# A change to a kernel

A Trainium2 kernel in Tile. Each change is traced through the code before it is run; then its result is given, and at the end why.

## The inputs

From the reference program:

~~~python
D_MODEL = 1024
BATCH = 1
SEQ = 1024
DEPTH = 1
DEC_BATCH = 8
DEC_SEQ = 16
PAST_LEN = 512
CHUNK = 64
MIX_WIDTH = D_MODEL
DN_WIDTH = MIX_WIDTH // 2
DN_HEADS = 4
DN_HEAD_DIM = DN_WIDTH // DN_HEADS
CONV_WIDTH = 4
CONV_CH = 3 * DN_WIDTH
POOL_WIDTH = MIX_WIDTH - DN_WIDTH
POOL_WINDOWS = (2, 4, 8, 16)
POOL_GROUPS = len(POOL_WINDOWS)
POOL_GROUP_DIM = POOL_WIDTH // POOL_GROUPS
POOL_HIST = max(POOL_WINDOWS) - 1
D_FF = 2816
N_IN = 4 * DN_WIDTH + 2 * DN_HEADS + POOL_WIDTH
EPS = 1e-6
kernel_name = "hybrid_deltanet_pool_macaron_step"
_drawn_inputs = setup_inputs
def setup_inputs(seed: int = 0) -> dict:
    key = jax.random.key(seed)
    ks = jax.random.split(key, 24)
    f32 = jnp.float32
    nrm = lambda k, shape, s: jax.random.normal(k, shape, f32) * s
    dt = jnp.exp(jax.random.uniform(ks[10], (DEPTH, DN_HEADS), f32, np.log(1e-3), np.log(1e-1)))
    return {
        "x_prompt": nrm(ks[0], (BATCH, SEQ, D_MODEL), 1.0),
        "x_sample": nrm(ks[1], (DEC_BATCH, DEC_SEQ, D_MODEL), 1.0),
        "state_delta": nrm(ks[2], (DEPTH, DEC_BATCH, DN_HEADS, DN_HEAD_DIM, DN_HEAD_DIM), 0.05),
        "state_conv": nrm(ks[3], (DEPTH, DEC_BATCH, CONV_WIDTH - 1, CONV_CH), 1.0),
        "state_pool": nrm(ks[4], (DEPTH, DEC_BATCH, POOL_HIST, POOL_WIDTH), 1.0),
        "norm_ffn1": 1.0 + nrm(ks[5], (DEPTH, D_MODEL), 0.02),
        "w_ffn1_gate": nrm(ks[6], (DEPTH, D_MODEL, D_FF), D_MODEL ** -0.5),
        "w_ffn1_up": nrm(ks[7], (DEPTH, D_MODEL, D_FF), D_MODEL ** -0.5),
        "w_ffn1_down": nrm(ks[8], (DEPTH, D_FF, D_MODEL), D_FF ** -0.5),
        "norm_mix": 1.0 + nrm(ks[9], (DEPTH, D_MODEL), 0.02),
        "w_in": nrm(ks[11], (DEPTH, D_MODEL, N_IN), D_MODEL ** -0.5),
        "conv_w": nrm(ks[12], (DEPTH, CONV_WIDTH, CONV_CH), CONV_WIDTH ** -0.5),
        "a_log": jnp.log(jax.random.uniform(ks[13], (DEPTH, DN_HEADS), f32, 1.0, 16.0)),
        "dt_bias": dt + jnp.log(-jnp.expm1(-dt)),
        "o_norm": 1.0 + nrm(ks[14], (DEPTH, DN_HEAD_DIM), 0.02),
        "w_pool": nrm(ks[15], (DEPTH, POOL_GROUPS, POOL_GROUP_DIM, POOL_GROUP_DIM), POOL_GROUP_DIM ** -0.5),
        "pool_scale": 1.0 + nrm(ks[16], (DEPTH, POOL_WIDTH), 0.02),
        "w_out": nrm(ks[17], (DEPTH, MIX_WIDTH, D_MODEL), MIX_WIDTH ** -0.5),
        "norm_ffn2": 1.0 + nrm(ks[18], (DEPTH, D_MODEL), 0.02),
        "w_ffn2_gate": nrm(ks[19], (DEPTH, D_MODEL, D_FF), D_MODEL ** -0.5),
        "w_ffn2_up": nrm(ks[20], (DEPTH, D_MODEL, D_FF), D_MODEL ** -0.5),
        "w_ffn2_down": nrm(ks[21], (DEPTH, D_FF, D_MODEL), D_FF ** -0.5),
        "norm_final": 1.0 + nrm(ks[22], (D_MODEL,), 0.02),
    }
def setup_inputs(seed=0):
    import zlib
    import numpy as np
    out = dict(_drawn_inputs(seed))
    spreads = {}
    factors = {'norm_ffn1': 4.562,
     'o_norm': 8.0,
     'pool_scale': 5.667,
     'norm_ffn2': 8.0,
     'norm_final': 2.812}
    for name, (base, spread) in spreads.items():
        noise = np.random.default_rng([zlib.crc32(name.encode()), seed]).standard_normal(out[name].shape)
        drawn = base * np.exp(spread * noise) if base else spread * noise
        out[name] = __import__('jax').numpy.asarray(drawn.astype(out[name].dtype))
    for name, factor in factors.items():
        out[name] = (out[name] * factor).astype(out[name].dtype)
    return out
~~~

## The kernel

This version passes the check below. Parts that the changes do not touch are left out, as marked.

~~~python
from contextlib import ExitStack
import concourse.bass as bass
import concourse.tile as tile
from concourse import mybir
from concourse._compat import with_exitstack
F32 = mybir.dt.float32
F32R = mybir.dt.float32r
AF = mybir.ActivationFunctionType
ALU = mybir.AluOpType
AX = mybir.AxisListType
P = 128
PRIO = 0
D = 1024
KT = D // P
DFF = 2816
NF = DFF // P
SEQ = 1024
NB, NS = 8, 16
TOK = SEQ + NB * NS
NH = 4
EPS = 1e-6
CHUNKS = [(0, 512), (512, 320), (832, 320)]
HIST = 15
WINS = (2, 4, 8, 16)
C_ID, C_TRI, C_STRIL, C_TRIS, C_STRILS, C_BLK, C_M16, C_M32, C_M64, C_NBLK, C_LOW, C_LOWS = [i * P for i in range(12)]
C_E16 = 12 * P
C_IND = C_E16 + 16
C_REC = C_IND + 8
C_END = C_REC + 64
@with_exitstack
def trunk(ctx: ExitStack, tc: tile.TileContext, xin, s0, convst, poolst, cm_in, vec_in, small_in,
# ... lines 32 to 34 left out
    V, A, G, T, SY = nc.vector, nc.scalar, nc.gpsimd, nc.tensor, nc.sync
    class Products:
        t = 0.0
        def put(self, r, time):
            self.t += time
        def matmul(self, out, lhs, rhs, **k):
            n = 1
            for d in out.shape[1:]:
                n *= d
            self.put(nc.tensor.matmul(out, lhs, rhs, **k),
                     n / 2400 + .003 if lhs.dtype == F32R else max(n, lhs.shape[-1]) / 600)
        def transpose(self, out, lhs, rhs):
            self.put(nc.tensor.transpose(out, lhs, rhs), out.shape[-1] / 1200)
    T = Products()
    const = ctx.enter_context(tc.tile_pool(name="const", bufs=1, side="left"))
    psum = ctx.enter_context(tc.tile_pool(name="psum", bufs=2, space=bass.MemoryType.PSUM))
    main = ctx.enter_context(tc.tile_pool(name="main", bufs=1, side="left"))
    uid = [0]
    def nm(s):
        uid[0] += 1
        return f"{s}_{uid[0]}"
    def pt(tag, shape=None):
        t = psum.tile([P, 512], F32, tag=tag, name=nm("ps_" + tag))
        return t
    vec = const.tile([P, 32 + 48 + 8 + 1], F32, tag="vec", name="vec")
    SY.dma_start(vec, vec_in)
    ident = const.tile([P, P], F32, tag="ident", name="ident")
    ones = const.tile([P, P], F32, tag="ones", name="ones")
    V.memset(ones, 1.0)
    epst = const.tile([P, 1], F32, tag="epst", name="epst")
# ... lines 65 to 67 left out
    SIZE = {f"A{i}": 2048 for i in range(7)} | {f"B{i}": 2560 for i in range(7)} | {f"R{i}": 1024 for i in range(4)}
    SIZE |= {"Q": 2048} | {f"O{i}": 1024 for i in range(7)}
    SIZE |= {f"x{c}{i}": KT // 2 * n for c, (_, n) in enumerate(CHUNKS) for i in range(2)}
    def region(tag, dt=F32):
        return main.tile([P, SIZE[tag]], dt, tag=tag, name=nm(tag))
    for tag in SIZE:
        region(tag)
    X = [None] * 3
    def x_new(c):
        X[c] = [region(f"x{c}{i}").rearrange("p (k n) -> p k n", k=KT // 2) for i in range(2)]
    def x_dma(c, dram, back=False):
        o, n = CHUNKS[c][0] * KT, KT // 2 * CHUNKS[c][1]
        for i in range(2):
            t, d = X[c][i].rearrange("p k n -> p (k n)"), dram[:, o + i * n:o + (i + 1) * n]
            SY.dma_start(d if back else t, t if back else d)
    def xk(c, k):
        return X[c][k // 4][:, k % 4, :]
    class Slots:
        def __init__(self):
            self.mem, self.n = {}, {}
        def place(self, t, *items):
            o = 0
            for tag, cols, bufs in items:
                for _ in range(bufs):
                    self.mem.setdefault(tag, []).append(t[:, o:o + cols])
                    o += cols
            assert o <= t.shape[-1], (o, items)
        def get(self, tag, *dims, slot=None):
            ring = self.mem[tag]
            if slot is None:
                slot = self.n.get(tag, 0)
                self.n[tag] = slot + 1
            size = 1
            for d in dims:
                size *= d
            t = ring[slot % len(ring)][:, :size]
            if len(dims) == 2:
                t = t.rearrange("p (a b) -> p a b", a=dims[0])
            if len(dims) == 3:
                t = t.rearrange("p (a b c) -> p a b c", a=dims[0], b=dims[1])
            return t
    W = {}
    pending = []
    def pace(ins):
        if pending:
            with tc.issue_after(ins):
                pending.pop(0)()
    def weights(raws, splits):
        W.update(raws=raws, splits=splits, i=0)
    def load_unit(src, e=None):
        i = W["i"]
        W["i"] += 1
        m = src.shape[-1]
        raw = region(W["raws"][i % len(W["raws"])])[:, :m]
        pace(SY.dma_start(raw, src).ins)
        hi, lo = [region(t, F32R)[:, :m] for t in W["splits"][i % len(W["splits"])]]
        A.copy(hi, raw)
        (e or V).tensor_sub(lo, raw, hi.bitcast(F32))
        return [t.rearrange("p (k c) -> p k c", c=P) for t in (hi, lo)]
    def load_mix(src, kind):
        with tc.high_priority(offset=300):
            return load_unit(src, G if kind in "o" else V)
    def mm3(out, whi, wlo, mhi, mlo, start, stop):
        T.matmul(out, whi, mhi, start=start, stop=False)
        T.matmul(out, whi, mlo, start=False, stop=False)
        T.matmul(out, wlo, mhi, start=False, stop=stop)
    def rstd_parts(c, tmp, r, fast=True):
        o, n = CHUNKS[c]
        acc = None
        for k in range(KT):
            s = tmp("nacc" if k == 0 else "nsq")[:, :n]
            A.activation(s, xk(c, k), AF.Square)
            if acc is None:
                acc = s
            else:
                V.tensor_add(acc, acc, s)
        if fast:
            yield
            yield from rstd_rest(n, acc, r)
        else:
            ss = pt("d")[:, :n]
            T.matmul(ss, ones, acc, start=True, stop=True)
            A.activation(r, ss, AF.Sqrt, bias=epst, scale=1.0 / D)
            V.reciprocal(r, r)
    def rstd_rest(n, acc, r):
        at = [min(i, n - P) for i in range(0, n, P)]
# ... lines 154 to 156 left out
        rt = const.tile([P, 4], F32, tag="rt", name=nm("rt"), bufs=3)[:, :len(at)]
# ... lines 158 to 163 left out
        A.copy(r, pr)
    def rstd_of(c, tmp, r, fast):
        for _ in rstd_parts(c, tmp, r, fast):
            pass
        return r
    def scale_split(c, wi, hi, lo):
        for k in range(KT):
            w = vec[:, wi * 8 + k:wi * 8 + k + 1]
            A.mul(hi[k], xk(c, k), w)
            V.scalar_tensor_tensor(lo[k], xk(c, k), w, hi[k].bitcast(F32), ALU.mult, ALU.subtract)
    def h_tiles(c):
        n = CHUNKS[c][1]
        t = [region(f"A{i}", F32R).rearrange("p (k n) -> p k n", n=n) for i in range(4)]
        return [[t[2 * j + k // 4][:, k % 4, :] for k in range(KT)] for j in range(2)]
    PAIRS = ((256, "A", (0, 0)), (320, "B", (1, 2)))
    STEPS = "B11 B21 T2 T1 T3 T4 B22".split()
    def halves(p):
        n, _, cs = PAIRS[p]
        return [[X[c][i][:, :, j * n:(j + 1) * n] if p == 0 else X[c][i] for i in range(2)] for j, c in enumerate(cs)]
    def operands(p, wi, RS):
        n, reg, cs = PAIRS[p]
        ns = Slots()
        op, turn = {}, [0]
        def split(name, src):
            t = region(f"{reg}{STEPS.index(name)}", F32R)[:, :8 * n].rearrange("p (s k n) -> p s k n", s=2, k=4)
            A.copy(t[:, 0], src)
            turn[0] += 1
            e = V if (name in ("B11", "T1") if RS else turn[0] % 2) else G
            e.tensor_sub(t[:, 1], src, t[:, 0].bitcast(F32))
            op[name] = [[t[:, s, k, :] for k in range(4)] for s in range(2)]
        def norm(c):
            m = CHUNKS[c][1]
            r = RS.get(c)
            if r is None:
                if not ns.mem:
                    ns.place(region(f"{reg}6"), ("nacc", 512, 1), ("nsq", 512, 2), ("r", 512, 1))
                r = ns.get("r", m)
                for _ in rstd_parts(c, lambda tag: ns.get(tag, 512), r):
                    yield op
            for k in range(KT):
                V.scalar_tensor_tensor(xk(c, k), xk(c, k), vec[:, wi * 8 + k:wi * 8 + k + 1], r, ALU.mult, ALU.mult)
                if k == 3:
                    yield op
            yield op
        (l1, l2), (r1, r2) = halves(p)
        for c in cs[:1 + p]:
            yield from norm(c)
        split("B11", l1)
        V.tensor_sub(l1, l1, r1)
        yield op
        split("T1", l1)
        yield op
        split("B21", l2)
        V.tensor_sub(r1, r2, r1)
        yield op
        split("B22", r2)
        yield op
        V.scalar_tensor_tensor(r2, l1, -1.0, r2, ALU.mult, ALU.subtract)
        split("T2", r2)
        yield op
        split("T3", r1)
        yield op
        V.scalar_tensor_tensor(l2, r2, -1.0, l2, ALU.mult, ALU.subtract)
        split("T4", l2)
        yield op
    def plain(f, units, cs, H, RS, fs, gk):
        g, u = units
        for c in cs:
            n = CHUNKS[c][1]
            pg, pu = pt("a")[:, :n], pt("b")[:, :n]
            for ps, (whi, wlo) in ((pg, g), (pu, u)):
                for k in range(KT):
                    mm3(ps, whi[:, k, :], wlo[:, k, :], H[c][0][k], H[c][1][k], k == 0, k == KT - 1)
            sg, su, go = fs.get("sg", n), fs.get("su", n), fs.get("go", 2, n)
            V.tensor_mul(sg, pg, RS[c])
            A.activation(sg, sg, AF.Silu)
            V.tensor_mul(su, pu, RS[c])
            V.tensor_mul(sg, sg, su)
            A.copy(go[:, 0], sg)
            G.tensor_sub(go[:, 1], sg, go[:, 0].bitcast(F32))
            SY.dma_start(gk[c][f].rearrange("p (s n) -> p s n", s=2), go.bitcast(F32))
    def gate_up(p, op, fs, wg, wu, gk, beside=lambda f: None):
        n, _, cs = PAIRS[p]
        gs = Slots()
        if p == 0:
            gs.place(region("x00"), ("p1", n, 2), ("c2", n, 2), ("c3", n, 2), ("sum", 512, 1))
            gs.place(region("x01", F32R), ("go", 4 * n, 2))
        else:
            gs.place(region("x10"), ("p1", n, 2), ("c2", n, 2))
            gs.place(region("x11"), ("c3", n, 2), ("sum", 512, 1))
            for i in range(2):
                gs.place(region(f"x2{i}", F32R), ("go", 4 * n, 1))
        for i in range(4):
            gs.place(region(f"R{i}"), ("raw", 1024, 1))
        gs.place(region("Q"), ("raw", 1024, 1), ("s", 512, 2))
        ring = [0]
        def piece(*src, more=None):
            t = region(f"O{ring[0] % 7}", F32R)
            ring[0] += 1
            hi, lo = t[:, :512], t[:, 512:]
            if len(src) == 2:
                t = gs.get("s", 512)
                G.tensor_add(t, *src)
                src = [t]
            src = src[0]
            if more:
                G.tensor_add(more[0], src, more[1])
            A.copy(hi, src)
            V.tensor_sub(lo, src, hi.bitcast(F32))
            return [x.rearrange("p (k c) -> p k c", k=4) for x in (hi, lo)]
        def product(ps, w, name, start=True, stop=True):
            (whi, wlo), (hhi, hlo) = w, op[name]
            for k in range(4):
                T.matmul(ps, whi[:, k, :], hhi[k], start=start and k == 0, stop=False, skip_group_check=True)
                T.matmul(ps, whi[:, k, :], hlo[k], start=False, stop=False, skip_group_check=True)
                T.matmul(ps, wlo[:, k, :], hhi[k], start=False, stop=stop and k == 3, skip_group_check=True)
        def load(f):
            raws = gs.get("raw", 1024), gs.get("raw", 1024)
            SY.dma_start(raws[0], wg[f])
            pace(SY.dma_start(raws[1], wu[f]).ins)
            return [r[:, i * 512:(i + 1) * 512] for r in raws for i in range(2)]
        def early(f):
            g1, g2, u1, u2 = w = load(f)
            be = pt("c")[:, :n]
            sm = gs.get("sum", 512)
            product(be, piece(u1, u2, more=(sm, g1)), "T1")
            c3 = gs.get("c3", n)
            A.mul(c3, be, -1.0)
            return w, c3, sm
        def keep(f, j, go, src):
            A.copy(go[:, 2 * j], src)
            G.tensor_sub(go[:, 2 * j + 1], src, go[:, 2 * j].bitcast(F32))
            d = gk[cs[j]][f].rearrange("p (s n) -> p s n", s=2)
            SY.dma_start(d[:, :, j * n:(j + 1) * n] if p == 0 else d, go[:, 2 * j:2 * j + 2].bitcast(F32))
        def tail(f, u2, al, p1, go):
            product(al, piece(u2), "T4", False, True)
            V.scalar_tensor_tensor(p1, al, -1.0, p1, ALU.mult, ALU.mult)
            keep(f, 0, go, p1)
        last = nxt = None
        for i, f in enumerate(fs):
            al, ga = pt("a")[:, :n], pt("b")[:, :n]
            p1, c2, go = gs.get("p1", n), gs.get("c2", n), gs.get("go", 4, n)
            if i == 0:
                nxt = early(f)
            (g1, g2, u1, u2), c3, sm = nxt
            product(al, piece(g1), "B11", True, True)
            A.copy(p1, al)
            product(ga, piece(g2), "B21")
            V.tensor_add(p1, p1, ga)
            A.activation(p1, p1, AF.Silu)
            if last:
                tail(*last)
            product(al, piece(sm), "T2", False, True)
            V.tensor_sub(c2, al, c3)
            de = pt("d")[:, :n]
            product(de, piece(sm, g2), "B22")
            V.tensor_add(c2, c2, de)
            A.activation(c2, c2, AF.Silu)
            if i + 1 < len(fs):
                nxt = early(fs[i + 1])
            product(al, piece(g1, u1), "T3", False, True)
            V.tensor_sub(c3, c3, al)
            G.tensor_mul(c2, c2, c3)
            keep(f, 1, go, c2)
            last = (f, u2, al, p1, go)
            beside(f)
        tail(*last)
    def down(c, wd, home, beside, done):
        n = CHUNKS[c][1]
        cuts = [(f0, min(8, NF - f0)) for f0 in range(0, NF, 8)]
        beside = iter(beside)
        groups = [(0, 1)] + [(d,) for d in range(2, KT)]
        for ds in groups:
            ps = {d: pt("d")[:, :n] for d in ds}
            for f0, m in cuts:
                for d in ds:
                    whi, wlo = load_unit(wd[d][:, f0 * P:(f0 + m) * P])
                    for i in range(m):
                        f = f0 + i
                        mm3(ps[d], whi[:, i, :], wlo[:, i, :], home[f][:, :n], home[f][:, n:], f == 0, f == NF - 1)
                    next(beside, None)
            for d in ds:
                V.scalar_tensor_tensor(xk(c, d), ps[d], 0.5, xk(c, d), ALU.mult, ALU.add)
                if done:
                    done(d)
        for _ in beside:
            pass
    SPLITS = (("O0", "O1"), ("O2", "O3"), ("O4", "O5"))
    def half_step(wi, wg, wu, gk, early):
        first = wi == 0
        src = xin if first else x_keep
        n, reg, cs = PAIRS[1]
        weights(("R0", "R1", "R2", "R3"), SPLITS)
        fs, ns = Slots(), Slots()
        rows = []
        for i in range(6):
            t = region(f"A{i}", F32R)
            rows += [t[:, j * n:(j + 1) * n] for j in range(6)]
        H = {c: [rows[16 * j + 8 * s:16 * j + 8 * s + 8] for s in range(2)] for j, c in enumerate(cs)}
        fs.place(region("x00"), ("sg", n, 2), ("su", n, 2))
        fs.place(region("x01", F32R), ("go", 2 * n, 2))
        ns.place(region("B6"), ("nacc", 512, 1), ("nsq", 512, 2))
        rq = region("Q")
        RS = {c: rq[:, j * 512:j * 512 + n] for j, c in enumerate(cs)}
        def norm(c):
            rstd_of(c, lambda tag: ns.get(tag, 512), RS[c], True)
        units = []
        for c, w in ((1, wg), (2, wu)):
            if first and c == 1:
                units.append(load_unit(w[0]))
            if first:
                x_new(c)
                x_dma(c, xin)
            scale_split(c, wi, *H[c])
            if not units or c == 2:
                units.append(load_unit(w[0]))
            if first and c == 1:
                SY.dma_start(ident, cm_in[:, :P])
            norm(c)
            if not first:
                x_dma(c, x_keep, True)
        for f in range(early):
            plain(f, units if f == 0 else (load_unit(wg[f]), load_unit(wu[f])), cs, H, RS, fs, gk)
        op = None
        for op in operands(1, wi, RS):
            pass
        nxt = [None, None]
        def beside(f):
            if f == early:
                x_new(0)
                x_dma(0, src)
            if f == early + 1:
                nxt[0] = operands(0, wi, {})
            if f > early:
                nxt[1] = next(nxt[0], nxt[1])
        gate_up(1, op, range(early, NF), wg, wu, gk, beside)
        for op in nxt[0]:
            nxt[1] = op
        fetch(1, gk, "B0", "B1", "B2", "B3", "B4", "B5")
        gate_up(0, nxt[1], range(NF), wg, wu, gk)
        rest()
    def downs(wd, gk, src, done=lambda c: None, after=lambda c: ()):
        weights(("R0", "R1", "O6"), SPLITS)
        x_new(1)
        fetch_x(1, src)
        fetch(0, gk, "B6", "x20", "x21", *[f"A{i}" for i in range(7)])
        x_new(0)
        fetch_x(0, src)
        down(1, wd, homes[1], (), done(1))
        rest()
        fetch(0, gk, "B0", "B1")
        rest()
        x_new(2)
        fetch(2, gk, "B2", "B3", "B4", "B5")
        fetch_x(2, src)
        down(0, wd, homes[0], after(1), done(0))
        rest()
        fetch(2, gk, "B6", "B0")
        rest()
        down(2, wd, homes[2], after(0), done(2))
        for _ in after(2):
            pass
        homes.clear()
    homes = {}
    def fetch(c, gk, *where):
        homes.setdefault(c, [])
        out = homes[c]
        n = 2 * CHUNKS[c][1]
        for tag in where:
            t = region(tag, F32R)
            for i in range(min(SIZE[tag] // n, NF - len(out))):
                f = len(out)
                out.append(t[:, i * n:(i + 1) * n])
                pending.append(lambda f=f: SY.dma_start(out[f].bitcast(F32), gk[c][f]))
    def fetch_x(c, dram):
        o, n = CHUNKS[c][0] * KT, KT // 2 * CHUNKS[c][1]
        for i in range(2):
            pending.append(lambda i=i: SY.dma_start(X[c][i].rearrange("p k n -> p (k n)"), dram[:, o + i * n:o + (i + 1) * n]))
    def rest():
        while pending:
            pending.pop(0)()
    half_step(0, wg1, wu1, g_keep, 4)
    downs(wd1, g_keep, xin)
    weights(("R0", "R1", "O6"), SPLITS)
    ms = Slots()
    mt = ms.get
    WIDE = HIST + 512 + NB * (HIST + NS)
    cm = region("Q")[:, :C_END]
    SY.dma_start(cm, cm_in)
    def cmat(c):
        return cm[:, c:c + P]
# ... lines 455 to 467 left out
    rb = mt("rstd", 640)
# ... lines 469 to 485 left out
    wab = const.tile([P, KT, 16], F32R, tag="wab", name="wab")
    A.copy(wab[:, :, 0:8], wabr)
    V.tensor_sub(wab[:, :, 8:16], wabr, wab[:, :, 0:8].bitcast(F32))
    S = [None] * NH
    free = [mt("S", P) for _ in range(5)]
    def ms_extra(t, n):
        return {tag: t[:, i * n:(i + 1) * n] for i, tag in enumerate(("k", "q", "gate"))}
    R = [mt("big", 512), rb[:, :320], rb[:, 320:]]
    ROWS = ((0, 1, 2, 0), (1, 0, 2, 1))
    def mix_block(blk, hb, extra, zrow):
# ... lines 496 to 498 left out
        H = [hb[c] for c in chunks]
        RS = R[0] if blk == 0 else rb
# ... lines 501 to 522 left out
            def col(i, w=4):
                return sc[:, i, :nu * 4].rearrange("p (u h) -> p u h", h=4)
            def bc(t):
                return t.unsqueeze(1).to_broadcast([P, nu, NH])
# ... lines 527 to 559 left out
        def project(w, evac):
            whi, wlo = w
            for i, ((o, n), (hi, lo)) in enumerate(zip(offs, H)):
                ps = pt("a")[:, :n]
                for k in range(KT):
                    mm3(ps, whi[:, k, :], wlo[:, k, :], hi[k], lo[k], k == 0, k == KT - 1)
                    if k % 4 == 4 - 1 and k < KT - 1:
                        yield 0
                with tc.high_priority(offset=PRIO):
                    evac(i, o, n, ps)
                yield 0
        def history(raw, hst, i, o, n, ps):
            m = min(o + n, 512) - o
            V.tensor_mul(raw[:, hst + o:hst + o + m], ps[:, :m], RS[:, o:o + m])
            if m < n:
                sv = raw[:, hst + 512:hst + 512 + NB * (hst + NS)].rearrange("p (b t) -> p b t", b=NB)
                V.tensor_mul(sv[:, :, hst:], ps[:, m:].rearrange("p (b t) -> p b t", b=NB),
                     RS[:, 512:640].rearrange("p (b t) -> p b t", b=NB))
# ... lines 578 to 602 left out
        def out_part(h, *parts):
            for j in range(2):
                w = load_mix(wout[2 * h + j], 'o')
                for (o, n), c in zip(offs, chunks):
                    for d in range(4):
                        po = pt("d")[:, :n]
                        for i, (hi, lo) in enumerate(parts):
                            mm3(po, w[0][:, 4 * i + d, :], w[1][:, 4 * i + d, :], hi[:, o:o + n], lo[:, o:o + n], i == 0, i == 1)
                        x = xk(c, 4 * j + d)
                        with tc.high_priority(offset=0):
                            V.tensor_add(x, x, po)
                        yield 0
        def oz_split(src, hi=None, lo=None, e=None):
            if hi is None:
                hi, lo = mt("ozh", 640), mt("ozl", 640)
            A.copy(hi[:, :nt], src)
            (e or V).tensor_sub(lo[:, :nt], src, hi[:, :nt].bitcast(F32))
            return hi, lo
        def p3(n):
            return pt("b")[:, :n * P].rearrange("p (u c) -> p u c", c=P)
        def get(tag, n, *dims):
            return mt(tag, 4, *dims)[:, :n] if n > 1 else mt(tag + "s", 1, *dims)
        def prework(h, q, k, v, samp):
# ... lines 626 to 644 left out
            DT = get("DT", n, P)
# ... lines 646 to 688 left out
        def inverse(pw):
# ... lines 690 to 704 left out
            def xrow(u, m):
                o = 16 * m if m < 8 else 128 + 8 * (m - 8) - 8
                return Xs[:, u, o + m + 1:o + 16]
# ... lines 708 to 717 left out
            U = pw["U"]
# ... lines 719 to 777 left out
            def finish():
                po = pt("c")[:, :P]
                T.transpose(po, osb, ident)
                gv = gate[:, pw["c0"] + u * P:pw["c0"] + (u + 1) * P]
                V.scalar_tensor_tensor(gv, gv, vec[:, 88:89], po, ALU.mult, ALU.mult)
# ... lines 783 to 866 left out
        def row_of(tag, h):
            row = 0 if tag == "v" else ROWS[blk][h]
            return extra[tag] if row == 2 else mt(tag, 640, slot=row)
        def proj(h):
            k = yield from conv_proj(1, h)
            q = yield from conv_proj(0, h)
            return k, q
        def gate_proj(h):
            gate = row_of("gate", h)
            wgt = load_mix(win[12 + h], 'g')
            yield from project(wgt, lambda i, o, n, ps: V.tensor_mul(gate[:, o:o + n], ps, RS[:, o:o + n]))
            A.activation(gate[:, :nt], gate[:, :nt], AF.Silu)
            return gate
# ... lines 880 to 915 left out
        def mapped(g, z, wpl):
            for o, n in offs:
                ps = pt("d")[:, :n]
                T.matmul(ps, wpl, z[:, o:o + n], start=True, stop=True)
                A.mul(z[:, o:o + n], ps, vec[:, 80 + g:81 + g])
# ... lines 921 to 969 left out
    def pair(acc, *sq):
        turn = [0]
        def get(tag):
            if tag == "nacc":
                return acc
            turn[0] += 1
            return sq[turn[0] % 2]
        return get
# ... lines 978 to 980 left out
    ahead = region("B4")
    z2 = ahead[:, 1536:]
    ahead = ms_extra(ahead, 512)
    blocks = {"A": mix_block(0, hb, ahead, lambda g: z2 if g % 2 == 0 else mt("z", WIDE))}
    def second():
        rows = []
        for tag in ("A0", "A1", "A2", "A3", "B4"):
            t = region(tag, F32R)
            rows += [t[:, i * 320:(i + 1) * 320] for i in range(SIZE[tag] // 320)]
        hb = {c: [rows[16 * (c - 1) + 8 * s:16 * (c - 1) + 8 * s + 8] for s in range(2)] for c in (1, 2)}
        for c in (1, 2):
            scale_split(c, 1, *hb[c])
        blocks["B"] = mix_block(1, hb, kept, lambda g: mt("z", WIDE))
        yield 1.5
    kept = {}
    def spill():
        x_dma(0, x_keep, True)
        kept.update(ms_extra(region("x00"), 640))
        xs = region("x01")
        ms.place(xs, ("S8", 1024, 1), ("kds", P, 2), ("vss", P, 2), ("ATs", P, 2), ("Us", P, 2))
        yield 0
    def task(name):
        b, w = name[0], name[1]
        if w == "H":
            return second()
        if w == "X":
            return spill()
        return blocks[b](w, int(name[2]))
    names = [b + w + str(h) for b in "AB" for w in "pvgmowycnx" for h in range(NH)] + ["Ad0", "Bd0", "Ar0", "BH0", "BX0"]
    names += ["B" + w + str(h) for w in "tzs" for h in range(NH)]
    after = {n: set() for n in names}
    def rule(n, *before):
        after[n].update(before)
    def prev(n, k=1):
        i = int(n[2]) - k
        return n[:2] + str(i) if i >= 0 else "A" + n[1] + str(i + NH) if n[0] == "B" and "A" + n[1] + "0" in after else None
# ... lines 1017 to 1053 left out
    assert not [n for n in fill if n not in names] and len(set(fill)) == len(fill)
    T.t = 0.0
    done, live = {}, {}
    cur = None
    left = list(urgent)
# ... lines 1059 to 1062 left out
        if cur is None and fill and all(i in done for i in after[fill[0]]):
# ... lines 1064 to 1093 left out
    half_step(2, wg2, wu2, g_keep, 4)
# ... lines 1095 to 1097 left out
    def square(c):
        def add(d):
            n = CHUNKS[c][1]
            t = nt.get("nsq" if d else "nacc", n)
            A.activation(t, xk(c, d), AF.Square)
            if d:
                V.tensor_add(squares[c], squares[c], t)
            else:
                squares[c] = t
        return add
# ... lines 1108 to 1141 left out
_OUTS = [("y", (P, KT * TOK)), ("pdelta", (NH, P, P)), ("pconv", (P, 36)), ("ppool", (P, 60)),
         ("sdelta", (NH, P, NB * P)), ("sconv", (P, 12 * NB * 3)), ("spool", (4, P, NB * HIST))]
def kernel(**inputs):
# ... lines 1145 to 1150 left out
    xin = np.concatenate([xT[:, :, o:o + n].transpose(1, 0, 2).reshape(P, KT * n) for o, n in CHUNKS], axis=1)
    def downs(w):
        return w.reshape(NF, P, KT, P).transpose(2, 1, 0, 3).reshape(KT, P, NF * P)
    def cols(w):
        return w.reshape(KT, P, -1, P).transpose(2, 1, 0, 3).reshape(-1, P, KT * P)
# ... lines 1156 to 1180 left out
    args = [nc.dram_tensor(k, v.shape, mybir.dt.from_np(v.dtype), kind="ExternalInput").ap() for k, v in arrays.items()]
    args += [nc.dram_tensor("out_" + k, s, F32, kind="ExternalOutput").ap() for k, s in _OUTS]
    args.append(nc.dram_tensor("x_keep", (P, KT * TOK), F32, kind="Internal").ap())
    args += [nc.dram_tensor(f"g_keep{c}", (NF, P, 2 * n), F32, kind="Internal").ap() for c, (_, n) in enumerate(CHUNKS)]
# ... lines 1185 to 1202 left out
~~~

## The check

Each version is built for the chip and then run in the instruction-level simulator with its race detector on. The run must end, and the outputs must be finite and agree with the reference within bounds. A version can fail by a data race, a semaphore race, a deadlock, NaN or inf, wrong values, a read of memory that it has not written, or a refusal by the build. The simulator fills memory that was never written with NaN and refuses most reads of bytes that still belong to an earlier tile. Tile gives a tile its slot at its first write; tiles of one tag take their slots in the order in which the code first writes them, while other ready work may be reordered; a deadlock over slots is found when the kernel is built.

## Change 1, to the kernel above

~~~diff
--- before.py
+++ after.py
@@ -114,19 +114,29 @@
                 pending.pop(0)()
     def weights(raws, splits):
         W.update(raws=raws, splits=splits, i=0)
-    def load_unit(src, e=None):
+    def load_unit(src, rows=None, e=None):
         i = W["i"]
         W["i"] += 1
-        m = src.shape[-1]
+        m = len(rows) * P if rows else src.shape[-1]
         raw = region(W["raws"][i % len(W["raws"])])[:, :m]
-        pace(SY.dma_start(raw, src).ins)
+        if rows:
+            o = 0
+            while o < len(rows):
+                n = 1
+                while o + n < len(rows) and rows[o + n] == rows[o] + n:
+                    n += 1
+                ins = SY.dma_start(raw[:, o * P:(o + n) * P], src[:, rows[o] * P:(rows[o] + n) * P]).ins
+                o += n
+        else:
+            ins = SY.dma_start(raw, src).ins
+        pace(ins)
         hi, lo = [region(t, F32R)[:, :m] for t in W["splits"][i % len(W["splits"])]]
         A.copy(hi, raw)
         (e or V).tensor_sub(lo, raw, hi.bitcast(F32))
         return [t.rearrange("p (k c) -> p k c", c=P) for t in (hi, lo)]
     def load_mix(src, kind):
         with tc.high_priority(offset=300):
-            return load_unit(src, G if kind in "o" else V)
+            return load_unit(src, None, G if kind in "o" else V)
     def mm3(out, whi, wlo, mhi, mlo, start, stop):
         T.matmul(out, whi, mhi, start=start, stop=False)
         T.matmul(out, whi, mlo, start=False, stop=False)
@@ -175,39 +185,28 @@
         n = CHUNKS[c][1]
         t = [region(f"A{i}", F32R).rearrange("p (k n) -> p k n", n=n) for i in range(4)]
         return [[t[2 * j + k // 4][:, k % 4, :] for k in range(KT)] for j in range(2)]
-    PAIRS = ((256, "A", (0, 0)), (320, "B", (1, 2)))
     STEPS = "B11 B21 T2 T1 T3 T4 B22".split()
-    def halves(p):
-        n, _, cs = PAIRS[p]
-        return [[X[c][i][:, :, j * n:(j + 1) * n] if p == 0 else X[c][i] for i in range(2)] for j, c in enumerate(cs)]
-    def operands(p, wi, RS):
-        n, reg, cs = PAIRS[p]
+    N = CHUNKS[1][1]
+    N0 = CHUNKS[0][1]
+    def operands(wi):
         ns = Slots()
+        ns.place(region("B6"), ("nacc", 512, 1), ("nsq", 512, 2), ("r", 512, 1))
         op, turn = {}, [0]
         def split(name, src):
-            t = region(f"{reg}{STEPS.index(name)}", F32R)[:, :8 * n].rearrange("p (s k n) -> p s k n", s=2, k=4)
+            t = region(f"B{STEPS.index(name)}", F32R)[:, :8 * N].rearrange("p (s k n) -> p s k n", s=2, k=4)
             A.copy(t[:, 0], src)
             turn[0] += 1
-            e = V if (name in ("B11", "T1") if RS else turn[0] % 2) else G
-            e.tensor_sub(t[:, 1], src, t[:, 0].bitcast(F32))
+            (V if turn[0] % 2 else G).tensor_sub(t[:, 1], src, t[:, 0].bitcast(F32))
             op[name] = [[t[:, s, k, :] for k in range(4)] for s in range(2)]
-        def norm(c):
-            m = CHUNKS[c][1]
-            r = RS.get(c)
-            if r is None:
-                if not ns.mem:
-                    ns.place(region(f"{reg}6"), ("nacc", 512, 1), ("nsq", 512, 2), ("r", 512, 1))
-                r = ns.get("r", m)
-                for _ in rstd_parts(c, lambda tag: ns.get(tag, 512), r):
-                    yield op
+        (l1, l2), (r1, r2) = X[1], X[2]
+        for c in (1, 2):
+            r = ns.get("r", N)
+            for _ in rstd_parts(c, lambda tag: ns.get(tag, 512), r):
+                yield op
             for k in range(KT):
                 V.scalar_tensor_tensor(xk(c, k), xk(c, k), vec[:, wi * 8 + k:wi * 8 + k + 1], r, ALU.mult, ALU.mult)
-                if k == 3:
+                if k % 4 == 3:
                     yield op
-            yield op
-        (l1, l2), (r1, r2) = halves(p)
-        for c in cs[:1 + p]:
-            yield from norm(c)
         split("B11", l1)
         V.tensor_sub(l1, l1, r1)
         yield op
@@ -226,37 +225,8 @@
         V.scalar_tensor_tensor(l2, r2, -1.0, l2, ALU.mult, ALU.subtract)
         split("T4", l2)
         yield op
-    def plain(f, units, cs, H, RS, fs, gk):
-        g, u = units
-        for c in cs:
-            n = CHUNKS[c][1]
-            pg, pu = pt("a")[:, :n], pt("b")[:, :n]
-            for ps, (whi, wlo) in ((pg, g), (pu, u)):
-                for k in range(KT):
-                    mm3(ps, whi[:, k, :], wlo[:, k, :], H[c][0][k], H[c][1][k], k == 0, k == KT - 1)
-            sg, su, go = fs.get("sg", n), fs.get("su", n), fs.get("go", 2, n)
-            V.tensor_mul(sg, pg, RS[c])
-            A.activation(sg, sg, AF.Silu)
-            V.tensor_mul(su, pu, RS[c])
-            V.tensor_mul(sg, sg, su)
-            A.copy(go[:, 0], sg)
-            G.tensor_sub(go[:, 1], sg, go[:, 0].bitcast(F32))
-            SY.dma_start(gk[c][f].rearrange("p (s n) -> p s n", s=2), go.bitcast(F32))
-    def gate_up(p, op, fs, wg, wu, gk, beside=lambda f: None):
-        n, _, cs = PAIRS[p]
-        gs = Slots()
-        if p == 0:
-            gs.place(region("x00"), ("p1", n, 2), ("c2", n, 2), ("c3", n, 2), ("sum", 512, 1))
-            gs.place(region("x01", F32R), ("go", 4 * n, 2))
-        else:
-            gs.place(region("x10"), ("p1", n, 2), ("c2", n, 2))
-            gs.place(region("x11"), ("c3", n, 2), ("sum", 512, 1))
-            for i in range(2):
-                gs.place(region(f"x2{i}", F32R), ("go", 4 * n, 1))
-        for i in range(4):
-            gs.place(region(f"R{i}"), ("raw", 1024, 1))
-        gs.place(region("Q"), ("raw", 1024, 1), ("s", 512, 2))
-        ring = [0]
+    def gate_up(wi, wg, wu, gk, H, RB, cs, ahead):
+        gs, ring = Slots(), [0]
         def piece(*src, more=None):
             t = region(f"O{ring[0] % 7}", F32R)
             ring[0] += 1
@@ -271,9 +241,9 @@
             A.copy(hi, src)
             V.tensor_sub(lo, src, hi.bitcast(F32))
             return [x.rearrange("p (k c) -> p k c", k=4) for x in (hi, lo)]
-        def product(ps, w, name, start=True, stop=True):
-            (whi, wlo), (hhi, hlo) = w, op[name]
+        def product(ps, w, hs, start=True, stop=True):
             for k in range(4):
+                (whi, wlo), (hhi, hlo) = w, hs
                 T.matmul(ps, whi[:, k, :], hhi[k], start=start and k == 0, stop=False, skip_group_check=True)
                 T.matmul(ps, whi[:, k, :], hlo[k], start=False, stop=False, skip_group_check=True)
                 T.matmul(ps, wlo[:, k, :], hhi[k], start=False, stop=stop and k == 3, skip_group_check=True)
@@ -282,65 +252,126 @@
             SY.dma_start(raws[0], wg[f])
             pace(SY.dma_start(raws[1], wu[f]).ins)
             return [r[:, i * 512:(i + 1) * 512] for r in raws for i in range(2)]
-        def early(f):
-            g1, g2, u1, u2 = w = load(f)
-            be = pt("c")[:, :n]
-            sm = gs.get("sum", 512)
-            product(be, piece(u1, u2, more=(sm, g1)), "T1")
-            c3 = gs.get("c3", n)
+        def keep(f, c, go, src):
+            A.copy(go[:, 0], src)
+            G.tensor_sub(go[:, 1], src, go[:, 0].bitcast(F32))
+            SY.dma_start(gk[c][f].rearrange("p (s n) -> p s n", s=2), go.bitcast(F32))
+        H0 = [[H[s][4 * i:4 * i + 4] for s in range(2)] for i in range(2)]
+        def gated0(f, pg, pu):
+            sg, su, go = cs.get("sg", N0), cs.get("su", N0), cs.get("go", 2, N0)
+            V.tensor_mul(sg, pg, RB)
+            A.activation(sg, sg, AF.Silu)
+            yield
+            V.tensor_mul(su, pu, RB)
+            V.tensor_mul(sg, sg, su)
+            keep(f, 0, go, sg)
+            yield
+        def temps():
+            gs.place(region("x10"), ("p1", N, 2), ("c2", N, 2))
+            gs.place(region("x11"), ("c3", N, 2), ("sum", 512, 1))
+            for i in range(2):
+                gs.place(region(f"x2{i}", F32R), ("go1", 2 * N, 1), ("go2", 2 * N, 1))
+        def fifth(w):
+            be, sm, c3 = pt("c")[:, :N], gs.get("sum", 512), gs.get("c3", N)
+            product(be, piece(w[2], w[3], more=(sm, w[0])), op["T1"])
             A.mul(c3, be, -1.0)
-            return w, c3, sm
-        def keep(f, j, go, src):
-            A.copy(go[:, 2 * j], src)
-            G.tensor_sub(go[:, 2 * j + 1], src, go[:, 2 * j].bitcast(F32))
-            d = gk[cs[j]][f].rearrange("p (s n) -> p s n", s=2)
-            SY.dma_start(d[:, :, j * n:(j + 1) * n] if p == 0 else d, go[:, 2 * j:2 * j + 2].bitcast(F32))
-        def tail(f, u2, al, p1, go):
-            product(al, piece(u2), "T4", False, True)
-            V.scalar_tensor_tensor(p1, al, -1.0, p1, ALU.mult, ALU.mult)
-            keep(f, 0, go, p1)
-        last = nxt = None
-        for i, f in enumerate(fs):
-            al, ga = pt("a")[:, :n], pt("b")[:, :n]
-            p1, c2, go = gs.get("p1", n), gs.get("c2", n), gs.get("go", 4, n)
-            if i == 0:
-                nxt = early(f)
-            (g1, g2, u1, u2), c3, sm = nxt
-            product(al, piece(g1), "B11", True, True)
+            return c3, sm
+        def left_gate(al, g1, g2):
+            p1, ga = gs.get("p1", N), pt("b")[:, :N]
+            w1 = piece(g1)
+            product(al, w1, op["B11"])
             A.copy(p1, al)
-            product(ga, piece(g2), "B21")
+            w2 = piece(g2)
+            product(ga, w2, op["B21"])
             V.tensor_add(p1, p1, ga)
             A.activation(p1, p1, AF.Silu)
-            if last:
-                tail(*last)
-            product(al, piece(sm), "T2", False, True)
+            return p1, w1, w2
+        def right_gate(al, sm, g2, c3):
+            c2, de = gs.get("c2", N), pt("d")[:, :N]
+            product(al, piece(sm), op["T2"], False)
             V.tensor_sub(c2, al, c3)
-            de = pt("d")[:, :n]
-            product(de, piece(sm, g2), "B22")
+            product(de, piece(sm, g2), op["B22"])
             V.tensor_add(c2, c2, de)
             A.activation(c2, c2, AF.Silu)
-            if i + 1 < len(fs):
-                nxt = early(fs[i + 1])
-            product(al, piece(g1, u1), "T3", False, True)
+            return c2
+        def right_up(f, al, g1, u1, c2, c3):
+            product(al, piece(g1, u1), op["T3"], False)
             V.tensor_sub(c3, c3, al)
-            G.tensor_mul(c2, c2, c3)
-            keep(f, 1, go, c2)
-            last = (f, u2, al, p1, go)
-            beside(f)
-        tail(*last)
+            V.tensor_mul(c2, c2, c3)
+            keep(f, 2, gs.get("go2", 2, N), c2)
+        def left_up(f, al, w4, p1):
+            product(al, w4, op["T4"], False)
+            V.scalar_tensor_tensor(p1, al, -1.0, p1, ALU.mult, ALU.mult)
+            keep(f, 1, gs.get("go1", 2, N), p1)
+        gs.place(region("Q"), ("raw", 1024, 1), ("s", 512, 2))
+        for i in range(4):
+            gs.place(region(f"R{i}"), ("raw", 1024, 1))
+        build = operands(wi)
+        op = None
+        for f in range(ahead):
+            g1, g2, u1, u2 = load(f)
+            pg, pu = pt("b")[:, :N0], pt("a")[:, :N0]
+            done = gated0(f, pg, pu)
+            product(pg, piece(g1), H0[0], True, False)
+            product(pg, piece(g2), H0[1], False, True)
+            next(done)
+            product(pu, piece(u1), H0[0], True, False)
+            product(pu, piece(u2), H0[1], False, True)
+            next(done)
+            for _ in range(3):
+                op = next(build, op)
+        for op in build:
+            pass
+        temps()
+        for f in range(ahead, NF):
+            g1, g2, u1, u2 = w = load(f)
+            c3, sm = fifth(w)
+            al = pt("a")[:, :N]
+            p1, w1, w2 = left_gate(al, g1, g2)
+            pg, pu = pt("b")[:, :N0], pt("c")[:, :N0]
+            done = gated0(f, pg, pu)
+            product(pg, w1, H0[0], True, False)
+            product(pg, w2, H0[1], False, True)
+            next(done)
+            c2 = right_gate(al, sm, g2, c3)
+            product(pu, piece(u1), H0[0], True, False)
+            right_up(f, al, g1, u1, c2, c3)
+            w4 = piece(u2)
+            product(pu, w4, H0[1], False, True)
+            next(done)
+            left_up(f, al, w4, p1)
+        yield
+        last = None
+        nxt = None
+        for f in range(ahead):
+            if not nxt:
+                w = load(f)
+                nxt = w, fifth(w)
+            (g1, g2, u1, u2), (c3, sm) = nxt
+            al = pt("a")[:, :N]
+            p1, _, _ = left_gate(al, g1, g2)
+            if last:
+                left_up(last[0], last[1], piece(last[2]), last[3])
+            c2 = right_gate(al, sm, g2, c3)
+            if f + 1 < ahead:
+                w = load(f + 1)
+                nxt = w, fifth(w)
+            right_up(f, al, g1, u1, c2, c3)
+            last = f, al, u2, p1
+        left_up(last[0], last[1], piece(last[2]), last[3])
     def down(c, wd, home, beside, done):
         n = CHUNKS[c][1]
-        cuts = [(f0, min(8, NF - f0)) for f0 in range(0, NF, 8)]
+        fs = list(home)
+        cuts = [(i, fs[i:i + 8]) for i in range(0, NF, 8)]
         beside = iter(beside)
         groups = [(0, 1)] + [(d,) for d in range(2, KT)]
         for ds in groups:
             ps = {d: pt("d")[:, :n] for d in ds}
-            for f0, m in cuts:
+            for at, cut in cuts:
                 for d in ds:
-                    whi, wlo = load_unit(wd[d][:, f0 * P:(f0 + m) * P])
-                    for i in range(m):
-                        f = f0 + i
-                        mm3(ps[d], whi[:, i, :], wlo[:, i, :], home[f][:, :n], home[f][:, n:], f == 0, f == NF - 1)
+                    whi, wlo = load_unit(wd[d], cut)
+                    for i, f in enumerate(cut):
+                        mm3(ps[d], whi[:, i, :], wlo[:, i, :], home[f][:, :n], home[f][:, n:], at + i == 0, at + i == NF - 1)
                     next(beside, None)
             for d in ds:
                 V.scalar_tensor_tensor(xk(c, d), ps[d], 0.5, xk(c, d), ALU.mult, ALU.add)
@@ -349,92 +380,73 @@
         for _ in beside:
             pass
     SPLITS = (("O0", "O1"), ("O2", "O3"), ("O4", "O5"))
-    def half_step(wi, wg, wu, gk, early):
+    AHEAD = 6
+    def half_step(wi, wg, wu, gk):
         first = wi == 0
         src = xin if first else x_keep
-        n, reg, cs = PAIRS[1]
-        weights(("R0", "R1", "R2", "R3"), SPLITS)
-        fs, ns = Slots(), Slots()
-        rows = []
-        for i in range(6):
-            t = region(f"A{i}", F32R)
-            rows += [t[:, j * n:(j + 1) * n] for j in range(6)]
-        H = {c: [rows[16 * j + 8 * s:16 * j + 8 * s + 8] for s in range(2)] for j, c in enumerate(cs)}
-        fs.place(region("x00"), ("sg", n, 2), ("su", n, 2))
-        fs.place(region("x01", F32R), ("go", 2 * n, 2))
-        ns.place(region("B6"), ("nacc", 512, 1), ("nsq", 512, 2))
-        rq = region("Q")
-        RS = {c: rq[:, j * 512:j * 512 + n] for j, c in enumerate(cs)}
-        def norm(c):
-            rstd_of(c, lambda tag: ns.get(tag, 512), RS[c], True)
-        units = []
-        for c, w in ((1, wg), (2, wu)):
-            if first and c == 1:
-                units.append(load_unit(w[0]))
-            if first:
+        x_new(0)
+        for i in range(2):
+            for j in range(2):
+                o = i * 4 * N0 + j * 2 * N0
+                SY.dma_start(X[0][i][:, 2 * j:2 * j + 2, :].rearrange("p k n -> p (k n)"), src[:, o:o + 2 * N0])
+        if first:
+            for c in (1, 2):
                 x_new(c)
-                x_dma(c, xin)
-            scale_split(c, wi, *H[c])
-            if not units or c == 2:
-                units.append(load_unit(w[0]))
-            if first and c == 1:
-                SY.dma_start(ident, cm_in[:, :P])
-            norm(c)
-            if not first:
+                pending.append(lambda c=c: x_dma(c, xin))
+        else:
+            for c in (1, 2):
                 x_dma(c, x_keep, True)
-        for f in range(early):
-            plain(f, units if f == 0 else (load_unit(wg[f]), load_unit(wu[f])), cs, H, RS, fs, gk)
-        op = None
-        for op in operands(1, wi, RS):
+        H = h_tiles(0)
+        cs = Slots()
+        cs.place(region("A4"), ("sg", N0, 2), ("su", N0, 1), ("rb", N0, 1))
+        cs.place(region("A5", F32R), ("go", 2 * N0, 2))
+        ns = Slots()
+        ns.place(region("A6"), ("nacc", 512, 1), ("nsq", 512, 2))
+        RB = cs.get("rb", N0)
+        if first:
+            SY.dma_start(ident, cm_in[:, :P])
+        scale_split(0, wi, *H)
+        rstd_of(0, lambda tag: ns.get(tag, 512), RB, True)
+        run = gate_up(wi, wg, wu, gk, H, RB, cs, AHEAD)
+        next(run)
+        homes.clear()
+        rows = list(range(AHEAD, NF)) + list(range(AHEAD))
+        fetch(1, gk, rows[:21], *[f"A{i}" for i in range(7)])
+        for _ in run:
             pass
-        nxt = [None, None]
-        def beside(f):
-            if f == early:
-                x_new(0)
-                x_dma(0, src)
-            if f == early + 1:
-                nxt[0] = operands(0, wi, {})
-            if f > early:
-                nxt[1] = next(nxt[0], nxt[1])
-        gate_up(1, op, range(early, NF), wg, wu, gk, beside)
-        for op in nxt[0]:
-            nxt[1] = op
-        fetch(1, gk, "B0", "B1", "B2", "B3", "B4", "B5")
-        gate_up(0, nxt[1], range(NF), wg, wu, gk)
         rest()
+        fetch(1, gk, rows[21:], "B0")
     def downs(wd, gk, src, done=lambda c: None, after=lambda c: ()):
         weights(("R0", "R1", "O6"), SPLITS)
         x_new(1)
         fetch_x(1, src)
-        fetch(0, gk, "B6", "x20", "x21", *[f"A{i}" for i in range(7)])
-        x_new(0)
-        fetch_x(0, src)
+        rows = list(range(NF))
+        fetch(0, gk, rows[:14], *[f"B{i}" for i in range(1, 7)], "x20", "x21")
         down(1, wd, homes[1], (), done(1))
         rest()
-        fetch(0, gk, "B0", "B1")
-        rest()
-        x_new(2)
-        fetch(2, gk, "B2", "B3", "B4", "B5")
-        fetch_x(2, src)
+        fetch(0, gk, rows[14:], "A0", "A1", "A2", "A3")
+        fetch(2, gk, rows[:4], "B0")
         down(0, wd, homes[0], after(1), done(0))
         rest()
-        fetch(2, gk, "B6", "B0")
+        fetch(2, gk, rows[4:], "B1", "B2", "B3", "B4", "B5")
+        x_new(2)
+        fetch_x(2, src)
         rest()
         down(2, wd, homes[2], after(0), done(2))
         for _ in after(2):
             pass
-        homes.clear()
     homes = {}
-    def fetch(c, gk, *where):
-        homes.setdefault(c, [])
-        out = homes[c]
+    def fetch(c, gk, rows, *where):
+        out = homes.setdefault(c, {})
         n = 2 * CHUNKS[c][1]
+        left = list(rows)
         for tag in where:
             t = region(tag, F32R)
-            for i in range(min(SIZE[tag] // n, NF - len(out))):
-                f = len(out)
-                out.append(t[:, i * n:(i + 1) * n])
+            for i in range(min(SIZE[tag] // n, len(left))):
+                f = left.pop(0)
+                out[f] = t[:, i * n:(i + 1) * n]
                 pending.append(lambda f=f: SY.dma_start(out[f].bitcast(F32), gk[c][f]))
+        assert not left
     def fetch_x(c, dram):
         o, n = CHUNKS[c][0] * KT, KT // 2 * CHUNKS[c][1]
         for i in range(2):
@@ -442,7 +454,7 @@
     def rest():
         while pending:
             pending.pop(0)()
-    half_step(0, wg1, wu1, g_keep, 4)
+    half_step(0, wg1, wu1, g_keep)
     downs(wd1, g_keep, xin)
     weights(("R0", "R1", "O6"), SPLITS)
     ms = Slots()
@@ -1091,7 +1103,7 @@
     SY.dma_start(pconv, cout.rearrange("p t j -> p (t j)"))
     SY.dma_start(sconv, scout.rearrange("p t b j -> p (t b j)"))
     SY.dma_start(ppool, ucar.rearrange("p g t -> p (g t)"))
-    half_step(2, wg2, wu2, g_keep, 4)
+    half_step(2, wg2, wu2, g_keep)
     nt = Slots()
     nt.place(region("Q"), ("nacc", 512, 1), ("nsq", 512, 1), ("r", 512, 2))
     squares = {}
~~~

### Trace

1. Hunks in order.
 - `load_unit(src, rows=None, e=None)`: takes a row list, issues one DMA per run of consecutive rows, and calls `pace` once. Touches R0, R1, O6 and the O pairs.
 - `load_mix`: passes `None` for `rows`.
 - `operands(wi)`: only chunks 1 and 2, using regions B0..B6.
 - `plain` goes; `gate_up` becomes a generator that mixes plain chunk 0 products with the seven-product pair. Touches Q, R0..R3, the O ring, x10..x21, PSUM tags a, b, c, d.
 - `down`: cuts follow the insertion order of the home dict.
 - `half_step`, `downs`, `fetch`: new placement of gate rows in A, B and x2 regions, and new points for `rest()`.
 - Two `half_step` calls lose an argument.

2. `load_unit` and `load_mix`. For rows 6..13 one run gives n = 8, `raw[:, 0:1024]` from `src[:, 768:1792]`. For chunk 1 the third cut is [0,1,2,3,4,5], m = 768, one run. The second cut is 14..21. Each DMA fills its own columns and the runs sum to m, so `A.copy(hi, raw)` reads only written bytes. `load_mix` puts G or V into `e`, the right position.

3. Start of `half_step`. Chunk 0 arrives in four DMAs; i=1, j=1 gives o = 2048 + 1024 = 3072, the k=6,7 columns. A4 holds 2·512 + 512 + 512 = 2048; A5 holds 2·1024; A6 holds 1536. H takes A0..A3. `ident` is loaded before `rstd_of`. Part of `rstd_rest` is left out; it is called with the same kind of arguments. RB is written before `gated0` reads it.

4. Are X[1] and X[2] read before their load in the first half step? Pending holds `x_dma(1)` and `x_dma(2)`. `load(0)` pops the first, and only then do three `next(build, op)` calls run. Chunk 1 costs at least one yield from `rstd_parts` and two at k=3 and k=7, so chunk 2 is first read at f=1, after `load(1)` popped its DMA. That ordering holds. In the later half step both chunks are stored to `x_keep` before the in-place multiplies.

5. `temps()` follows `for op in build`, so X[1] and X[2] have no later reader. x10: 4·320 = 1280, full. x11: 640 + 512 = 1152. x20 and x21: 640 + 640 each. Chunk 0's X is not overlaid, which is why `downs` may drop `x_new(0)`: `scale_split` only reads it.

6. O ring in the joint loop: eight pieces per f. w1 and w2 are pieces 1 and 2, consumed before piece 3; w4 is piece 7, consumed before the next f. No piece is used after its slot comes round again. PSUM: `al` is alone in its bank; B11 starts it, then T2, T3, T4 add with start False, and no other start touches that bank. The Trainium skill's PSUM page says that, transposes of 1- or 2-byte elements apart, only a `first_mm` matmul in the same bank and quadrant clears the bits, so the sums survive. `pg` and `pu` start on H0[0] and continue on H0[1]. `V.tensor_mul(sg, pg, RB)` has one PSUM input.

7. Second loop, f = 0..5. At f=1 `al(0)` and `al(1)` use both slots of tag a; `left_up(0)` ends before `al(2)` is written. Raw slots: f=0 uses 0,1; f=1 uses 2,3; f=2 uses 4,0. u2 of f=0 sits in slot 1 and is read before f=2 loads. `sm` for f+1 is written after `right_gate(f)`. The values stand.

8. Chunk 1 homes. A0..A6 give 7·3 = 21 rows: 6..21, then 0..4. Six loads pop rows 6..11, which the joint loop already stored. `rest()` after the run issues the others, after every `keep`. Row 5 goes to B0 and stays pending. In `down(1)` the queue is row 5, two x DMAs, then rows 0..13 of chunk 0. The first load pops row 5; it is read in cut 3. The x halves are popped by loads 2 and 3, before the first `scalar_tensor_tensor`. This closes.

9. Chunk 0 homes. Rows 0..13: B1..B6 give 12, x20 and x21 one each. `rest()` after `down(1)` issues any that remain and leaves pending empty. Then come `fetch(0, gk, rows[14:], "A0", "A1", "A2", "A3")` and `fetch(2, gk, rows[:4], "B0")`, with `down(0, ...)` directly next. The `rest()` that stood between fetch and down in the old code is gone. Does pacing issue rows 14..21 early enough?
 - Queue: 14, 15, 16, 17, 18, 19, 20, 21, then four chunk 2 rows.
 - Group (0,1), cuts 0..7, 8..15, 16..21, with d inside the cut.
 - Load 1 (cut 0, d=0) pops 14; load 2 (cut 0, d=1) pops 15.
 - Load 3 (cut 1, d=0) pops 16; its products read 8..15, all issued.
 - Load 4 (cut 1, d=1) pops 17.
 - Load 5 (cut 2, d=0) pops 18. Its products then run `for i, f in enumerate(cut)` over 16, 17, 18, 19, 20, 21.

10. Could anything else pop rows 19..21 before that read? `pace(ins)` stands outside the run loop of `load_unit`, and row runs are single here anyway. `next(beside, None)` walks `after(1)`, which is `()` in the first half step. `done(0)` returns None. So no further pop happens.

11. Consequence. `home[19]` is the second 1024 columns of the new A2 tile, in which only row 18 has a write ahead. `home[20]` and `home[21]` lie in the new A3 tile, which has no write at all before the matmul. Tile orders accesses by the order in which the code makes them, so the later DMA (popped by load 6) becomes a write after this read and cannot feed it. The matmul reads bytes that its tile never had written, or that still belong to the chunk 1 homes.

12. Remaining places. Chunk 2: B0 gives 4 rows and B1..B5 room for 20, of which 18 are used; `rest()` precedes `down(2)`, and `x_new(2)` follows the last use of x20 and x21. No fault there.

13. Weighing. Every traced step up to `down(1)` holds. The read of rows 19..21 in the third cut of `down(0)` depends on no schedule and occurs in the first half step. The forecast is a refused read of unwritten or foreign bytes; NaN reaching the sum, or a complaint at build about a tile read before any write, are less likely forms of the same fault.

Verdict before the run: it reads memory that it has not written, or goes out of bounds (chance of passing: 4 in 100).

### Result

The version read memory that it had not written, or went out of bounds.

~~~text
RuntimeError: Attempt to read data for sbuf tensor A2_498_5290 (id: 329) accessed memory that's potentially conflicting with
  - A2_334_3760 (line 72, id: 197)
~~~

## Trying a fix

Steps 9 to 11 found it. The read tile `A2_498_5290` fits the `A2` of chunk 0's late homes, whose row 19 is unwritten in the third cut; `A2_334_3760` is an earlier tile from line 72. The late rows' DMAs must be issued before `down(0, ...)`.

~~~diff
--- before.py
+++ after.py
@@ -426,4 +426,5 @@
         rest()
         fetch(0, gk, rows[14:], "A0", "A1", "A2", "A3")
+        rest()
         fetch(2, gk, rows[:4], "B0")
         down(0, wd, homes[0], after(1), done(0))
~~~

With `rest()` before the chunk 2 fetch, rows 14 to 21 all precede the first product of `down(0, ...)`. Their tiles A0 to A3 wait only for readers in `down(1, ...)`, which is already traced. The four B0 rows still drain one per load, over the first four of the 24 loads. No space is added. The remaining risk is a second fault in the joint loop or in the later half step, over left-out lines, that this error hid. Chance of passing: 82 in 100.

The patched version passed the check.

The run confirms that issuing rows 14 to 21 before `down(0, ...)` is enough for the check; the patched version was not run on a chip. The patch cures the fault. It gives up the pacing of those eight rows over the first loads, although rows 14 to 18 were already in time. A `rest()` directly after the chunk 2 fetch is another place, but it would also unpace the four B0 rows.

## Why change 1 failed

A read sees only the writes that the code has made before it, and a queued lambda in `pending` is not yet a write. The check's refusal of bytes that still belong to an earlier tile decides the case. Before the change, the `rest()` after `fetch(0, gk, "B0", "B1")` emptied the queue ahead of `down(0, ...)`.

A chip would likely be harmed (not run): the code issues the matmul with nothing making it wait for row 19's DMA, so chunk 1's leftover values would enter the sum.

The trace in hindsight. The forecast was right and by the real cause: steps 9 to 11 decided it. Step 7 is false where it says "f=0 uses 0,1; f=1 uses 2,3; f=2 uses 4,0" and "u2 of f=0 sits in slot 1". The `raw` counter already stands at 22·2 = 44, and 44 mod 5 = 4, so f=0 uses 4,0, f=1 uses 1,2 and f=2 uses 3,4, and that u2 is in slot 0. It is still read before f=2 loads. Step 3 leaned on the partly printed `rstd_rest`. The result settles the doubt in step 13 between a refused read and NaN; rows 20 and 21 were never reached. The pass of the patched version bears out step 12, which found no fault in the chunk 2 places.

To carry over. When a change alters where queued loads are issued or first read, count for each load call which queued rows have been issued before the first product that reads them, including rows read together in one cut.
